# A change to a kernel

A Trainium2 kernel in raw Bass. Each change is traced through the code before it is run; then its result is given, and at the end why.

## The inputs

From the reference program:

~~~python
D_MODEL = 1024
BATCH = 1
SEQ = 1024
DEPTH = 1
CONV_WIDTH = D_MODEL
CONV_K = 3
N_Q_HEADS = 16
N_KV_HEADS = 4
HEAD_DIM = 64
ATTN_WIDTH = N_Q_HEADS * HEAD_DIM
KV_WIDTH = N_KV_HEADS * HEAD_DIM
WINDOW = 128
BLOCK = 128
N_BRANCHES = 2
EPS = 1e-6
NEG_INF = -1e30
IN_SIZES = (CONV_WIDTH, CONV_WIDTH, CONV_WIDTH, CONV_WIDTH,
            ATTN_WIDTH, KV_WIDTH, KV_WIDTH, ATTN_WIDTH,
            N_BRANCHES * D_MODEL)
IN_COLS = sum(IN_SIZES)
SPLIT_POINTS = tuple(int(c) for c in np.cumsum(IN_SIZES)[:-1])
N_MEM = 256
MIX_WIDTH = D_MODEL
POOL_WIDTH = MIX_WIDTH // 2
POOL_GROUPS = 4
POOL_GROUP_DIM = POOL_WIDTH // POOL_GROUPS
POOL_WINDOWS = (2, 4, 8, 16)
GLA_VALUE_WIDTH = MIX_WIDTH - POOL_WIDTH
GLA_KEY_WIDTH = GLA_VALUE_WIDTH // 2
GLA_HEADS = 4
GLA_DK = GLA_KEY_WIDTH // GLA_HEADS
GLA_DV = GLA_VALUE_WIDTH // GLA_HEADS
GLA_GATE_RANK = 16
GLA_GATE_NORMALIZER = 16.0
GLA_CHUNK = 64
OFF_Q = POOL_WIDTH
OFF_K = OFF_Q + GLA_KEY_WIDTH
XATTN_HEADS = 4
def setup_inputs(seed=0):
    out = dict(first_inputs(seed))
    for name, value in second_inputs(seed + 1).items():
        if name != "x":
            out[name + "_2"] = value
    return out
def setup_inputs(seed=0):
    import zlib
    import numpy as np
    out = dict(_drawn_inputs(seed))
    spreads = {}
    factors = {'q_norm_g': 8.0,
     'k_norm_g': 8.0,
     'sinks': 25.643,
     'gate_b': 8.0,
     'gk_b_2': 3.309,
     'gla_norm_w_2': 3.01,
     'norm_xattn_w_2': 8.0,
     'norm_mem_w_2': 7.201,
     'ffn_conv_b_2': 46.766,
     'norm_ffn_w_2': 8.0}
    for name, (base, spread) in spreads.items():
        noise = np.random.default_rng([zlib.crc32(name.encode()), seed]).standard_normal(out[name].shape)
        drawn = base * np.exp(spread * noise) if base else spread * noise
        out[name] = __import__('jax').numpy.asarray(drawn.astype(out[name].dtype))
    for name, factor in factors.items():
        out[name] = (out[name] * factor).astype(out[name].dtype)
    return out
~~~

## The kernel

This version passes the check below. Parts that the changes do not touch are left out, as marked.

~~~python
from contextlib import ExitStack
from itertools import accumulate
import concourse.bass as bass
from concourse import mybir
F32 = mybir.dt.float32
F32R = mybir.dt.float32r
U32 = mybir.dt.uint32
ALU = mybir.AluOpType
ACT = mybir.ActivationFunctionType
AX_X = mybir.AxisListType.X
P = 128
D = 1024
S = 1024
KT = D // P
HALF = 512
NB = S // P
# ... lines 17 to 20 left out
MEM = 256
# ... lines 22 to 25 left out
FF_TILES = FF // P
FF_GROUPS = (8, 8, 6)
# ... lines 28 to 51 left out
T_P = T_WO + 8
T_GL = T_P + 4
T_QK = T_GL + 1
T_V = T_QK + 4
T_R = T_V + 4
T_W2P = T_R + 4
T_WO2 = T_W2P + 8
T_XQ = T_WO2 + 8
# ... lines 60 to 67 left out
X_GROUPS = [(X_DENSE + _n, X_DENSE + _n + 1) for _n in range(16)]
T_XO = T_XQ + len(X_TILES)
T_FF = T_XO + 8
PLAIN = 3
T_DN = T_FF + 2 * PLAIN
T_LAST = T_DN + 8
# ... lines 74 to 80 stand in the diff
PCOL, _at = {}, 0
for _name, _n in PARAM_ROWS:
    PCOL[_name] = _at
    _at += _n
ROWS0 = _at
FFW = ROWS0
# ... lines 87 to 107 left out
def hybrid_then_mixer_kernel(nc, x, norm_g, w_in, conv_w, q_norm_g, k_norm_g, sinks, w_conv_out, w_attn_out,
# ... lines 109 to 113 left out
    with ctx:
# ... lines 115 to 121 left out
        A, B, C, DD, E = (base0 + n * BIG for n in range(5))
        WRING = base0 + 5 * BIG
# ... lines 124 to 131 left out
        whi = [at(f"whi{n}", [P, KT, P], F32R, WRING + (2 + n) * wbytes) for n in range(2)]
        wlo = [at(f"wlo{n}", [P, KT, P], F32R, WRING + (4 + n) * wbytes) for n in range(2)]
# ... lines 134 to 180 left out
        xraw = at("xraw", [P, NB, D], F32, C)
# ... lines 182 to 230 left out
        A, B, C, DD, E = C, DD, E, A, B
# ... lines 232 to 249 left out
        B, C = C, B
        resid = at("resid", [P, KT, S], F32, DD)
# ... lines 252 to 323 left out
        F_KEPT = [*range(8), *range(FF_TILES - FF_GROUPS[-1], FF_TILES)]
        fhi = {n: at(f"ffn_hi{n}", [P, S], F32R, f_at[n // 2] + 4096 * (n % 2)) for n in F_KEPT}
        flo = {n: at(f"ffn_lo{n}", [P, S], F32R, f_at[n // 2] + 8192 + 4096 * (n % 2)) for n in F_KEPT}
# ... lines 327 to 346 left out
        HB = NB // 2
        osq = at("out_square_sums", [P, NB, KT], F32, C + 8 * D)
        osum, oroot, oinv = (at(name, [P, NB], F32, C + 8 * D + 1024 + 32 * n)
# ... lines 350 to 355 left out
        def ps(n):
            return bank[n // 2][:, n % 2, :]
# ... lines 358 to 366 left out
        s_free = sem("acc_free")
# ... lines 368 to 428 left out
        s_fc = sem("out_copied")
        s_store = sem("out_stored")
# ... lines 431 to 496 left out
        s_out_normed = [sem(f"out_normed{n}") for n in range(2)]
        s_out_inverse = sem("out_inverse")
# ... lines 499 to 575 left out
        def _(sp):
# ... lines 577 to 581 left out
            def loads(t0, n, *srcs):
                m = len(srcs)
                with sp.Fori(0, n // m) as i:
                    for j, (w, c, step) in enumerate(srcs):
                        load(m * i + (t0 + j), (t0 + j) % 2, w[:, :, bass.ds(i * step + c, 1), :]
                             .rearrange("p k t n -> p k (t n)"))
# ... lines 588 to 660 left out
            loads(T_P, 4, (w2p, 0, 2), (w2p, 1, 2))
            load(T_GL, T_GL % 2, w2g[:, :, 0, :])
            loads(T_QK, 4, (w2q, 0, 2), (w2q, 1, 2))
            loads(T_V, 4, (w2v, 0, 2), (w2v, 1, 2))
            loads(T_R, 4, (w2r, 0, 2), (w2r, 1, 2))
            for t, w in ((T_W2P, tiles(w_out_2[0, 0:4 * P, :])), (T_WO2, tiles(w_out_2[0, 4 * P:8 * P, :]))):
                loads(t, 8, (w, 0, 2), (w, 1, 2))
            wq, wkv = tiles(xattn_wq_2[0]), tiles(xattn_wkv_2[0])
            for j in range(len(X_TILES) + KT):
                t = T_XQ + j
# ... lines 671 to 700 left out
            def next_pair(p, stored=None, last=False):
                sp.wait_ge(s_as, 4 * p + (AS0 + 4))
                sp.wait_ge(s_alo, 7 * p + (AHI0 + 3))
                if last:
                    load(T_DN, T_DN % 2, wd[:, :, 0, :])
                else:
                    load_gate(p + 1)
                if stored is not None and (not isinstance(p, int) or p):
                    store_f(stored)
                sp.wait_ge(s_alo, 7 * p + (AHI0 + 6))
                if last:
                    load(T_DN + 1, (T_DN + 1) % 2, wd[:, :, 1, :])
                else:
                    load_value(p + 1)
                if isinstance(p, int) and p == 0:
# ... lines 716 to 730 left out
            wd = tiles(ffn_w_down_2[0, 0:8 * P, :])
# ... lines 732 to 740 left out
            load(T_DN + 2, T_DN % 2, wd[:, :, 2, :])
            store_f(FF_TILES - 1)
            load(T_DN + 3, (T_DN + 1) % 2, wd[:, :, 3, :])
            loads(T_DN + 4, 4, (wd, 4, 2), (wd, 5, 2))
            wd1 = tiles(ffn_w_down_2[0, 8 * P:16 * P, :])
            wd = tiles(ffn_w_down_2[0, 16 * P:FF_TILES * P, :])
# ... lines 747 to 749 left out
            sp.wait_ge(s_wlo, T_LAST - 1)
            load_down(0, 0)
            sp.wait_ge(s_wlo, T_LAST)
            load_down(0, 1)
            for p in range(D_PAIRS):
# ... lines 755 to 758 left out
                else:
                    load(T_LAST, T_LAST % 2, wd[:, :, 0, :])
                sp.wait_ge(s_alo, DA0 + 7 * p + 6)
                if p < D_LAST:
                    load_down(p + 1, 1)
# ... lines 764 to 781 stand in the diff
            built.link(pool.memset(ident[:, :], 0.0))
            built.link(pool.affine_select(out=ident[:, :], in_=ident[:, :], compare_op=ALU.not_equal, fill=1.0,
                                          base=0, pattern=[[-1, P]], channel_multiplier=1))
            built.link(pool.memset(eps[:, :], EPS))
            built.link(pool.memset(ones[:, :], 1.0))
# ... lines 787 to 801 left out
            late = [(rows[0:4 * FF_TILES, 1, :], fw[0:4 * FF_TILES, :]),
                    (rows[0:2 * FF_TILES, 2, :], fw[4 * FF_TILES:6 * FF_TILES, :]),
                    (rows[2 * FF_TILES:4 * FF_TILES, 2, :], ffn_conv_b_2.rearrange("a (t n) -> (a t) n", n=P)),
                    (sink[:, :], sinks.broadcast_to([P, HEADS]))]
# ... lines 806 to 811 left out
            def sum_squares(n, f, buf):
                pool.wait_ge(s_sq, f + (8 * n + 1))
                if isinstance(f, int) and f == 0:
# ... lines 815 to 937 left out
            for n in range(4):
                if n:
                    pool.wait_ge(s_back, 16 * n)
                pool.dma_start(resid[:, 2 * n:2 * n + 2, :], spill_v[:, 2 * n:2 * n + 2, :]).then_inc(s_back, 16)
# ... lines 942 to 958 left out
            pool.wait_ge(s_acc, 2 * T_XQ)
# ... lines 960 to 1001 left out
            pool.wait_ge(s_acc, 2 * T_LAST)
# ... lines 1003 to 1009 left out
        def _(pe):
            def each(sem, base):
                return lambda k, h: None if h else (sem, base + k + 1)
            def dense(t, slot, hi, lo, k_tiles=KT, ready=None, free=None):
                pe.wait_ge(s_wlo, t + 1)
                for h in range(2):
                    pe.wait_ge(s_free, 2 * t + (h - 3 if free is None else free[h]))
                    acc = ps(2 * slot + h)
                    for k in range(k_tiles):
                        if ready is not None and ready(k, h) is not None:
                            pe.wait_ge(*ready(k, h))
                        xh, xl = hi[:, k, h * HALF:(h + 1) * HALF], lo[:, k, h * HALF:(h + 1) * HALF]
# ... lines 1022 to 1049 left out
            def turn_x(n):
                h, f = n // KT, n % KT
                pe.wait_ge(s_x[2 * h + f // 4], 16)
                acc = ring_bank(n)
# ... lines 1054 to 1056 left out
            def spread_r(h):
                acc = ring_bank(f"r{h}")
# ... lines 1059 to 1061 left out
            def key_step(t, n):
# ... lines 1063 to 1065 left out
                xh, xl = (x[:, k, h * HALF:(h + 1) * HALF] for x in (xhi, xlo))
# ... lines 1067 to 1169 left out
            def filler(first, end):
                for step in range(first, end):
# ... lines 1172 to 1176 left out
                    xh, xl = (x[:, k, h * HALF:(h + 1) * HALF] for x in (xhi, xlo))
# ... lines 1178 to 1210 left out
            def conv_product(a, b, to, p, q, inc=1):
# ... lines 1212 to 1220 left out
                for k in range(CHK):
                    if p == 0 and b == "t4":
                        pe.wait_ge(s_klo, FORM0 + 12 + k + 1)
                    xh, xl = cform_of(b, k)
# ... lines 1225 to 1255 left out
            def by_k(t, slot, hi, lo, order):
                pe.wait_ge(s_wlo, t + 1)
                pe.wait_ge(s_free, 2 * t - 2)
                for n, k in enumerate(order):
                    for h in range(2):
                        acc = ps(2 * slot + h)
                        xh, xl = hi[:, k, h * HALF:(h + 1) * HALF], lo[:, k, h * HALF:(h + 1) * HALF]
# ... lines 1263 to 1270 left out
            def y_product(a, b, to, p, q, inc=1):
# ... lines 1272 to 1278 left out
                for k in range(CHK):
                    if p == 0 and b in ("b11", "t4", "b22"):
                        pe.wait_ge(s_clo, {"b11": YB11, "t4": YT4, "b22": YB22}[b] + k + 1)
                    xh, xl = yfhi[b][:, k, :], yflo[b][:, k, :]
# ... lines 1283 to 1319 left out
            pe.wait_ge(s_wlo, T_GL + 1)
            for h in range(2):
                pe.wait_ge(s_free, 2 * T_GL + (h - 3))
# ... lines 1323 to 1354 left out
            def last_r_steps(h, steps):
                t, slot = T_W2P - 1, (T_W2P - 1) % 2
                for k in steps:
                    xh, xl = (x[:, k, h * HALF:(h + 1) * HALF] for x in (x2hi, x2lo))
# ... lines 1359 to 1362 left out
            def gla_turn(b):
# ... lines 1364 to 1366 left out
                if b >= 2:
                    pe.wait_ge(s_free, 2 * (T_W2P + b - 2) + 1)
# ... lines 1369 to 1422 left out
            def part(t, h, acc, hi, lo, sem, value, steps=range(4)):
                slot = t % 2
                pe.wait_ge(s_wlo, t + 1)
                for k in steps:
                    pe.wait_ge(sem, value if value else k + 1)
                    xh, xl = hi[:, k, h * HALF:(h + 1) * HALF], lo[:, k, h * HALF:(h + 1) * HALF]
# ... lines 1429 to 1437 left out
            pe.wait_ge(s_wlo, T_W2P)
            pe.wait_ge(s_free, 2 * T_W2P - 5)
            last_r_steps(0, range(KT)).then_inc(s_acc, 1)
            pe.wait_ge(s_gk_used, 8)
            pe.wait_ge(s_free, 2 * T_W2P - 2)
# ... lines 1443 to 1448 left out
            pe.wait_ge(s_free, 2 * T_W2P - 1)
            for b in range(NB):
# ... lines 1451 to 1456 left out
                if b == 2:
                    pe.wait_ge(s_free, 2 * T_W2P)
# ... lines 1459 to 1481 left out
            def mem_tile(t, slot):
                pe.wait_ge(s_wlo, t + 1)
                pe.wait_ge(s_free, 2 * t - 3)
                acc = ps(2 * slot)[:, 0:MEM]
# ... lines 1486 to 1490 left out
            def mem_v_out(t, slot, n):
                h = VO[n][0]
                pe.wait_ge(s_wlo, t + 1)
                pe.wait_ge(s_free, 2 * (T_XQ + X_TILES.index(("v", 2 * h + 1)) + 1))
# ... lines 1495 to 1529 left out
            def x_scores(u):
                h, j = u // 4, u % 4
                if j == 0:
                    for kind in ("q", "k"):
                        pe.wait_ge(s_free, 2 * (T_XQ + X_TILES.index((kind, 2 * h + 1)) + 1))
# ... lines 1535 to 1554 left out
            def first_out(h):
# ... lines 1556 to 1558 left out
                for k in range(KT):
                    if k == 6:
                        pe.wait_ge(s_x_pt_lo, 14 + 2 * h)
                    xh, xl = xphi[:, k, h * HALF:(h + 1) * HALF], xplo[:, k, h * HALF:(h + 1) * HALF]
# ... lines 1563 to 1586 left out
            def form_product(a, b, to, p, q, inc=1):
# ... lines 1588 to 1593 left out
                for k in range(HK):
                    if first and b == "t4":
                        pe.wait_ge(s_xlo, 36 + k + 1)
                    xh, xl = form_of(b, k)
# ... lines 1598 to 1626 left out
            def down_tile(t, slot, n0):
                pe.wait_ge(s_wlo, t + 1)
                for h in range(2):
                    pe.wait_ge(s_free, 2 * t + (h - 3))
                    for k in range(8):
                        pe.wait_ge(s_ffn_lo, n0 + k + 1)
                        xh, xl = fhi[n0 + k][:, h * HALF:(h + 1) * HALF], flo[n0 + k][:, h * HALF:(h + 1) * HALF]
                        pe.matmul(ps(2 * slot + h), whi[slot][:, k, :], xh, start=(k == 0), stop=False)
                        pe.matmul(ps(2 * slot + h), whi[slot][:, k, :], xl, start=False, stop=False)
                        last = pe.matmul(ps(2 * slot + h), wlo[slot][:, k, :], xh, start=False, stop=(k == 7))
                    last.then_inc(s_acc, 1)
            def first_down_tile():
                slot = T_DN % 2
                pe.wait_ge(s_wlo, T_DN + 1)
                for ks in (range(0, 6), range(6, 8)):
                    for h in range(2):
                        for k in ks:
                            pe.wait_ge(s_ffn_lo, k + 1)
                            xh, xl = fhi[k][:, h * HALF:(h + 1) * HALF], flo[k][:, h * HALF:(h + 1) * HALF]
                            pe.matmul(ps(2 * slot + h), whi[slot][:, k, :], xh, start=(k == 0), stop=False)
                            pe.matmul(ps(2 * slot + h), whi[slot][:, k, :], xl, start=False, stop=False)
                            last = pe.matmul(ps(2 * slot + h), wlo[slot][:, k, :], xh, start=False, stop=(k == 7))
# ... lines 1649 to 1654 left out
            def last_down_tile():
                t, slot = T_LAST - 1, (T_LAST - 1) % 2
                pe.wait_ge(s_wlo, t + 1)
                pe.wait_ge(s_free, 2 * t - 2)
                for k in range(8):
                    for h in range(2):
                        xh, xl = fhi[k][:, h * HALF:(h + 1) * HALF], flo[k][:, h * HALF:(h + 1) * HALF]
                        pe.matmul(ps(2 * slot + h), whi[slot][:, k, :], xh, start=(k == 0), stop=False)
                        pe.matmul(ps(2 * slot + h), whi[slot][:, k, :], xl, start=False, stop=False)
                        last = pe.matmul(ps(2 * slot + h), wlo[slot][:, k, :], xh, start=False, stop=(k == 7))
# ... lines 1665 to 1669 left out
            def down_product(a, b, to, p, q, inc=1):
# ... lines 1671 to 1673 left out
                if p == 0 and to == "x":
                    pe.wait_ge(s_free, 2 * T_LAST - 2)
                if p == 1 and to == "x":
                    pe.wait_ge(s_free, 2 * T_LAST)
                for k in range(CHK):
                    if p == 0 and b in ("b11", "t4", "b22"):
                        pe.wait_ge(s_clo, {"b11": DB11, "t4": DT4, "b22": DB22}[b] + k + 1)
                    xh, xl = dfhi[b][:, k, :], dflo[b][:, k, :]
                    pe.matmul(o, dahi[a][:, k, :], xh, start=(k == 0 and not onto), stop=False, skip_group_check=True)
                    pe.matmul(o, dahi[a][:, k, :], xl, start=False, stop=False, skip_group_check=True)
# ... lines 1684 to 1700 left out
                pe.wait_ge(s_cp, DCP + 3 * p + 3)
                down_product("a22", "t4", "y", p, q, 2 if last else 1)
                pe.wait_ge(s_c, DC + 5 * p + 1)
                down_product("s4", "b22", "z", p, q)
            down_product("a11", "b11", "x", 0, 0)
# ... lines 1706 to 1735 stand in the diff
                    pe.wait_ge(s_c, DC + 5 * (D_LAST - 1 + n) + 4)
# ... lines 1737 to 1743 stand in the diff
                pairs = (C_PAIRS if t >= T_YB else 0) + (Y_PAIRS if t >= T_WO else 0) + (FORM_PAIRS if t >= T_DN else 0) \
                    + (D_PAIRS if t >= T_LAST else 0)
# ... lines 1746 to 1752 stand in the diff
                act.wait_ge(s_w[slot], i * (8 * m) + 16 * (t0 // 2 + 1 + C_PAIRS + Y_PAIRS))
                act.wait_ge(s_acc, i * (2 * m) + 2 * (t0 - 1))
                act.activation(whi[slot][:, :, :], wraw[slot][:, :, :], ACT.Copy).then_inc(s_whi, 1)
            def root(n):
                act.wait_ge(s_sum, 8 * (n + 1))
                act.activation(sphi[:, :], ssum[:, :], ACT.Copy).then_inc(s_ssp, 1)
                for h in range(2):
                    act.wait_ge(s_ms, 2 * n + h + 1)
                    act.activation(ps(4 + h), ps(4 + h), ACT.Sqrt, bias=eps[:, 0:1], scale=1.0 / D)\
# ... lines 1762 to 1781 left out
            def x_square(b):
# ... lines 1783 to 1786 left out
                act.activation(sq[0][:, :], xraw[:, b, :], ACT.Square, accum_out=xss[:, b:b + 1]).then_inc(s_sq, 1)
            for n in range(2 * KT):
                h, f = n // KT, n % KT
                half = slice(h * HALF, (h + 1) * HALF)
                acc = ps(4 + ring.index(n) % 4)
                g = PCOL["norm_g"] + f
                act.wait_ge(s_xt, n + 1)
                last = act.activation(xhi[:, f, half], acc, ACT.Copy, scale=pcol[:, g:g + 1])
                if n % 2 and n < KT:
                    last = act.activation(xt32[:, f, half], acc, ACT.Copy)
# ... lines 1797 to 1801 left out
                if n == KT + 3 or n == 2 * KT - 1:
                    b = n - KT - 3
                    act.wait_ge(s_sq, b + 4)
                    act.activation(xroot[:, b:b + 4], xss[:, b:b + 4], ACT.Sqrt, bias=eps[:, 0:1],
                                   scale=1.0 / D).then_inc(s_rs, 1)
            act.wait_ge(s_acc, 3)
            split(2, 0)
            for t in range(2):
                act.wait_ge(s_free, 3 + t)
                act.activation(rk[t][:, :], kraw[:, t, :], ACT.Square).then_inc(s_ksq, 1)
# ... lines 1812 to 1819 left out
            def q_square(n, h):
# ... lines 1821 to 1824 left out
                act.activation(qsq[n % 2][:, h * HALF:(h + 1) * HALF], ps(2 * (t % 2) + h), ACT.Square)\
# ... lines 1826 to 1843 left out
            def query_root(i):
                act.wait_ge(s_qvar, i + 1)
                part = rq[:, :, i, :, :].rearrange("p b h s -> p b (h s)")
                act.activation(part, part, ACT.Sqrt, bias=eps[:, 0:1], scale=1.0 / DH).then_inc(s_qrs, 1)
# ... lines 1848 to 1851 left out
            zeros = ident[:, :].rearrange("p (a n) -> p a n", a=1).broadcast_to([P, KV, P])
            for t in range(2, T_F):
# ... lines 1854 to 1860 left out
                if t == 2:
                    for n in range(4):
                        act.wait_ge(s_kms, n + 1)
                        act.activation(rk[n // 2][:, (n % 2) * HALF:(n % 2 + 1) * HALF], ps(4 + n), ACT.Sqrt,
                                       bias=eps[:, 0:1], scale=1.0 / DH).then_inc(s_krs, 1)
# ... lines 1866 to 1893 left out
            def exps(u, par):
                act.wait_ge(s_neg, u + 1)
                for hh in range(4):
                    act.activation(Sx[par][:, hh, :], Sx[par][:, hh, :], ACT.Exp, bias=nm[par][:, hh:hh + 1],
                                   accum_out=sums[par][:, hh:hh + 1])
# ... lines 1899 to 1984 left out
            def conv_tap(b):
# ... lines 1986 to 1991 left out
                act.activation(tv[:, :], cu2[:, 0, 0:S], ACT.Copy, scale=pcol[:, c:c + 1]).then_inc(s_tap0, 1)
# ... lines 1993 to 2084 left out
            def gate_tanh(n):
# ... lines 2086 to 2088 left out
                act.activation(g, g, ACT.Tanh, scale=0.5, bias=hgb[:, c:c + 1]).then_inc(s_gt, 1)
# ... lines 2090 to 2205 left out
            def residual(n, t0, hi, g):
                with act.Fori(0, 4) as i:
                    for j in range(2):
# ... lines 2209 to 2211 left out
                        act.activation(hi[:, bass.ds(f, 1), :], resid[:, bass.ds(f, 1), :], ACT.Copy,
                                       scale=pcol[:, bass.ds(f + g, 1)]).then_inc(s_xhi, 1)
                        hold(act, s_sum, f + (8 * n - 1))
                        act.activation(sq[j][:, :].rearrange("p (a n) -> p a n", a=1), resid[:, bass.ds(f, 1), :],
                                       ACT.Square).then_inc(s_sq, 1)
# ... lines 2217 to 2222 left out
            act.wait_ge(s_free, 2 * (T_GL + 1))
# ... lines 2224 to 2231 left out
            def gate_exps(m):
# ... lines 2233 to 2236 left out
                for h in range(2):
# ... lines 2238 to 2241 left out
                    act.activation(ghalf[:, :], gsum[:, half], ACT.Exp, scale=1.0 / 16).then_inc(s_gk_exp, 1)
                    act.wait_ge(s_gk_used, n + 1)
                    act.activation(ghalf[:, :], gsum[:, half], ACT.Exp, scale=-1.0 / 16)
                    act.activation(gk[:, m, half], gk[:, m, half], ACT.Exp, scale=1.0 / 16).then_inc(s_gk_exp, 1)
# ... lines 2246 to 2283 left out
            def gla_root(b):
# ... lines 2285 to 2287 left out
                act.activation(groot[:, :], bank[2][:, 0, 2 * P:2 * P + 4], ACT.Sqrt, bias=eps[:, 0:1],
                               scale=1.0 / P).then_inc(s_gla_o_root, 1)
# ... lines 2290 to 2317 left out
            for h in range(4):
                last = act.activation(gdlo[:, h, :], ident[:, :], ACT.Copy, scale=ginvlo[:, h:h + 1])
# ... lines 2320 to 2323 left out
            for f in range(KT):
# ... lines 2325 to 2327 left out
                act.dma_start(spill_v[:, f, :], resid[:, f, :]).then_inc(s_x3_stored, 16)
                act.activation(x3hi[:, f, :], resid[:, f, :], ACT.Copy, scale=pcol[:, c:c + 1]).then_inc(s_xhi, 1)
                act.wait_ge(s_sum, f + 15)
                act.activation(sq[f % 2][:, :], resid[:, f, :], ACT.Square).then_inc(s_sq, 1)
            def x_q_hi(j, h):
                t, n = T_XQ + j, X_TILES[j][1]
                act.wait_ge(s_acc, 2 * t + h + 1)
                act.activation(xqhi[:, n, h * HALF:(h + 1) * HALF], ps(2 * (t % 2) + h), ACT.Copy).then_inc(s_xq_hi, 1)
            def x_tile(j):
                kind, n = X_TILES[j]
                t, slot = T_XQ + j, (T_XQ + j) % 2
# ... lines 2339 to 2361 left out
            for a in range(2):
                act.activation(R[:, :], mraw[:, a, :], ACT.Square, accum_out=stats[:, a:a + 1])\
                    .then_inc(s_mem_squared, 1)
                act.wait_ge(s_mem_squared, a + 1)
            act.activation(stats[:, 2:4], stats[:, 0:2], ACT.Sqrt, bias=eps[:, 0:1], scale=1.0 / D)\
                .then_inc(s_mem_squared, 1)
            split(T_XQ + 2, T_XQ % 2)
            x_q_hi(0, 1)
            act.wait_ge(s_ms, 6)
            act.activation(xroot3[:, :], ps(4)[:, 0:NB], ACT.Sqrt, bias=eps[:, 0:1], scale=1.0 / D).then_inc(s_rs, 2)
            act.wait_ge(s_mem_inverse, 2)
            for a in range(2):
                act.activation(mraw[:, a, :], mraw[:, a, :], ACT.Copy, scale=stats[:, 4 + a:5 + a])\
                    .then_inc(s_mem_scaled, 1)
            x_tile(1)
            for c in range(4):
                act.wait_ge(s_mem_turned, c + 1)
                for f in range(2 * c, 2 * c + 2):
                    last = act.activation(mthi[:, f, :], ps(4 + c)[:, (f % 2) * MEM:(f % 2 + 1) * MEM], ACT.Copy,
                                          scale=pcol[:, PCOL["norm_mem_w_2"] + f:PCOL["norm_mem_w_2"] + f + 1])
# ... lines 2382 to 2385 left out
            def x_exps(u):
# ... lines 2387 to 2390 left out
                for a in range(2):
                    b = 2 * j + a
                    last = act.activation(xsx[j % 2][:, a, :], ps(4 + j % 2)[:, a * MEM:(a + 1) * MEM], ACT.Exp,
                                          bias=nm[j % 2][:, a:a + 1], scale=xpos[:, b:b + 1],
                                          accum_out=sums[j % 2][:, a:a + 1])
# ... lines 2396 to 2403 left out
            def x3_back(h):
                if h:
                    act.wait_ge(s_x3_back, 16 * h)
                act.dma_start(resid[:, 2 * h:2 * h + 2, :], spill_v[:, 2 * h:2 * h + 2, :]).then_inc(s_x3_back, 16)
# ... lines 2408 to 2418 left out
            x_exps(4 * XHEADS - 1)
            x3_back(XHEADS - 1)
            x_turned_hi(4 * XHEADS - 2)
            split(T_XO + 1, (T_XO + 1) % 2)
            x_turned_hi(4 * XHEADS - 1)
# ... lines 2424 to 2445 stand in the diff
                first = isinstance(p, int) and p == 0
                src = {"a11": wraw[G0][:, 0:HK, :], "a12": wraw[G0][:, HK:KT, :], "a22": wraw[G1][:, HK:KT, :]}.get(name)
                if src is None:
                    ready = {"s1": 1, "s2": 2, "s4": 3, "s3": 4}
                    act.wait_ge(s_as, 4 * p + (AS0 + ready[name]))
# ... lines 2451 to 2465 left out
                elif name == "a11":
                    act.wait_ge(s_m, M0 + 1 if isinstance(p, int) and p == 1 else 7 * p + (M0 - 8))
# ... lines 2468 to 2473 left out
            def form_term(k, h):
                if k:
                    act.wait_ge(s_braw, BRAW0 + 4 * k - (0 if h else 3))
                act.activation(bx[h][:, :], resid[:, k, h * HALF:(h + 1) * HALF], ACT.Copy, scale=gain(k))\
# ... lines 2478 to 2488 left out
            def tap0(n, u, dst, c):
                if n is not None and (not isinstance(n, int) or n):
# ... lines 2491 to 2494 left out
                act.activation(dst[:, :], u[:, 0:S], ACT.Identity, bias=pcol[:, cut(n + (c + FFW + 6 * FF_TILES), 1)],
                               scale=pcol[:, cut(n + (c + FFW), 1)]).then_inc(s_tap0, 1)
# ... lines 2497 to 2520 left out
            def y_begin(p, q):
                act.wait_ge(s_m, M0 + 1 if isinstance(p, int) and p == 0 else 7 * p + (M0 - 1))
                if not isinstance(p, int) or p >= 2:
                    act.wait_ge(s_c, 4 * p + (R0 - 6))
                act.activation(ps(FORM_BANKS[q]["y"]), ps(FORM_BANKS[q]["x"]), ACT.Copy).then_inc(s_cp, 1)
            def copy_v(p, q, last=False):
                act.wait_ge(s_m, 7 * p + (M0 + (2 if last else 3)))
                if not isinstance(p, int) or p:
                    act.wait_ge(s_c, 4 * p + (R0 - 1))
                act.activation(vb[:, :], ps(FORM_BANKS[q]["y"]), ACT.Copy).then_inc(s_cp, 1)
            def copy_u3(p, q, last=False):
                act.wait_ge(s_m, 7 * p + (M0 + (4 if last else 5)))
                act.wait_ge(s_tap, 2 * p + (TAP0 + 2 * PLAIN - (0 if isinstance(p, int) and p == 0 else 1)))
                act.activation(uv[:, 2 + HALF:2 + S], ps(FORM_BANKS[q]["y"]), ACT.Copy).then_inc(s_cp, 1)
            def f_hi(n):
                o = n if n < 8 else n - N_LAST + 8
                act.wait_ge(s_x[o % 4], 16 * (o // 4 + 2))
                act.activation(fhi[n][:, :], fraw[n][:, :], ACT.Copy).then_inc(s_ffn_hi, 1)
# ... lines 2539 to 2612 left out
            def down_weight_hi(name, p):
# ... lines 2614 to 2621 left out
                if p == 0:
                    if name == "a11":
                        act.wait_ge(s_conv_stored, DST + 16 * CHK)
                    if name == "a12":
                        act.wait_ge(s_acc, 2 * T_LAST)
# ... lines 2627 to 2635 left out
            def down_y_begin(p, q):
                act.wait_ge(s_m, DM + (7 * p - 1 if p else 1))
                if p == 1:
                    act.wait_ge(s_free, 2 * T_LAST)
# ... lines 2640 to 2673 left out
            def down_step(p, q):
                down_weight_hi("s4", p)
                if p == D_LAST:
# ... lines 2677 to 2683 left out
                    split(T_LAST, T_LAST % 2)
# ... lines 2685 to 2687 left out
                    split(T_LAST + 1, (T_LAST + 1) % 2)
# ... lines 2689 to 2698 left out
                down_weight_hi("s1", p + 1)
                down_weight_hi("a12", p + 1)
                down_weight_hi("s2", p + 1)
                down_copy_u3(p, q)
                down_weight_hi("s3", p + 1)
                down_y_begin(p + 1, 1 - q)
# ... lines 2705 to 2712 stand in the diff
                if n == KT + 1:
                    result_root(0)
                if n == KT + 2:
# ... lines 2716 to 2731 stand in the diff
                    return
                dve.tensor_tensor(wlo[slot][:, 0:n, :], wraw[slot][:, 0:n, :], whi[slot][:, 0:n, :].bitcast(F32),
                                  ALU.subtract).then_inc(s_wlo, 1)
            def evac(t, h, slot, dst, parts=(0, P), bank_at=None):
                dve.wait_ge(s_acc, 2 * t + (h + 1))
                lo, hi = parts
                acc = ps(2 * slot + h if bank_at is None else bank_at)
                ins = dve.tensor_tensor(dst, acc[lo:hi, :], R[lo:hi, h * HALF:(h + 1) * HALF], ALU.mult)
# ... lines 2740 to 2754 left out
            def first_lower(n):
                h, f = n // KT, n % KT
                half = slice(h * HALF, (h + 1) * HALF)
                acc = ps(4 + ring.index(n) % 4)
                g = PCOL["norm_g"] + f
                dve.wait_ge(s_xh0, n + 1)
                dve.scalar_tensor_tensor(out=xlo[:, f, half], in0=acc, scalar=pcol[:, g:g + 1],
                                         in1=xhi[:, f, half].bitcast(F32), op0=ALU.mult, op1=ALU.subtract)\
                    .then_inc(s_xl0, 1)
                if n % 2 == 0 or n >= KT:
                    dve.tensor_copy(xt32[:, f, half], acc).then_inc(s_xc, 1)
            def first_diag(h):
                dve.wait_ge(s_rs, h + 1)
                blocks = slice(4 * h, 4 * h + 4)
                order.link(dve.reciprocal(xinv[:, blocks], xroot[:, blocks]))
                dve.tensor_tensor(xdiag[:, h, :, :], ident[:, :].rearrange("p (a n) -> p a n", a=1)
                                  .broadcast_to([P, 4, P]), xinv[:, blocks].rearrange("p (b a) -> p b a", a=1)
                                  .broadcast_to([P, 4, P]), ALU.mult).then_inc(s_sum, 4)
# ... lines 2773 to 2830 left out
            def query_var(i):
                dve.wait_ge(s_qsum_t, i + 1)
                sums_i = ps(SUM_BANKS[i])[:, 0:NB * 8].rearrange("p (b s h) -> p b h s", b=NB, s=2)
                for s in range(2):
                    last = dve.tensor_tensor(rq[:, :, i, :, s], sums_i[:, :, :, s],
                                             xinv2[:, :].rearrange("p (b a) -> p b a", a=1).broadcast_to([P, NB, 4]),
                                             ALU.mult)
                last.then_inc(s_qvar, 1)
            def query_inverse(i):
                dve.wait_ge(s_qrs, i + 1)
                part = rq[:, :, i, :, :].rearrange("p b h s -> p b (h s)")
                order.link(dve.reciprocal(part, part))
                order.link(dve.tensor_scalar(part, part, float(DH) ** -0.5, None, ALU.mult))
            def value_lo(c):
                dve.wait_ge(s_v, c + 1)
                blocks = vst[:, 1 + 2 * c:3 + 2 * c, :, :]
                dve.tensor_tensor(blocks[:, :, :, DH:P], ps(V_BANKS[c]).rearrange("p (b g n) -> p b g n", b=2, g=KV),
                                  blocks[:, :, :, 0:DH].bitcast(F32), ALU.subtract).then_inc(s_vlo, 1)
# ... lines 2849 to 3404 left out
            for h in range(2):
                evac(T_GL, h, T_GL % 2, glow[:, h * HALF:(h + 1) * HALF], (0, 32)).then_inc(s_free, 1)
# ... lines 3407 to 3480 left out
            evac(T_W2P - 1, 0, (T_W2P - 1) % 2, r32[:, 3, 0:HALF]).then_inc(s_free, 1)
# ... lines 3482 to 3506 left out
            def gla_diag(b):
# ... lines 3508 to 3523 left out
                dve.tensor_tensor(gdlo[:, :, :], eye, ginvlo[:, :].rearrange("p (h a) -> p h a", a=1)
                                  .broadcast_to([P, 4, P]), ALU.mult).then_inc(s_gla_diag, 1)
# ... lines 3526 to 3543 left out
            def add_result(t, f, h, acc):
                dve.wait_ge(s_acc, 2 * t + (h + 1))
                r = resid[:, f, h * HALF:(h + 1) * HALF]
                dve.tensor_tensor(r, acc, r, ALU.add).then_inc(s_free, 1)
# ... lines 3548 to 3550 left out
            evac(T_W2P - 1, 1, (T_W2P - 1) % 2, r32[:, 3, HALF:S]).then_inc(s_free, 1)
# ... lines 3552 to 3907 left out
            def down_weight_sum(name, p):
# ... lines 3909 to 3911 left out
                if name == "s1":
# ... lines 3913 to 3915 left out
                    else:
                        dve.wait_ge(s_acc, 2 * (T_LAST - 1))
                    ins = dve.tensor_tensor(to, a21, a22, ALU.add)
                if name == "s2":
# ... lines 3920 to 3922 left out
                    else:
                        dve.wait_ge(s_acc, 2 * T_LAST)
# ... lines 3925 to 3948 left out
            def z_add(p, q):
                dve.wait_ge(s_m, DM + 7 * p + (3 if p == D_LAST else 2))
                r = resid[:, 2 * p + 1, HALF:S]
                dve.tensor_tensor(r, ps(DBANKS[q]["z"]), r, ALU.add).then_inc(s_c, 1)
            def v_add(p):
                dve.wait_ge(s_cp, DCP + 3 * p + 2)
                r = resid[:, 2 * p, HALF:S]
                dve.tensor_tensor(r, vb[:, :], r, ALU.add).then_inc(s_c, 1)
            def u_add(p):
                dve.wait_ge(s_cp, DCP + 3 * p + 3)
                dve.wait_ge(s_c, DC + 5 * p + 1)
                r = resid[:, 2 * p + 1, HALF:S]
                dve.tensor_tensor(r, du3[:, :], r, ALU.add).then_inc(s_c, 1)
            def xy_add(p, q):
                dve.wait_ge(s_m, DM + 7 * p + 7)
                r = resid[:, 2 * p:2 * p + 2, 0:HALF]
                dve.tensor_tensor(r, bank[DBANKS[q]["x"] // 2][:, :, :], r, ALU.add).then_inc(s_c, 1)
            def z_last(p, q):
                dve.wait_ge(s_m, DM + 7 * p + 8)
                dve.wait_ge(s_c, DC + 5 * p + 4)
                r = resid[:, 2 * p, HALF:S]
# ... lines 3970 to 3991 left out
            def down_step(p, q):
# ... lines 3993 to 3995 left out
                if p == D_LAST:
# ... lines 3997 to 3999 left out
                    split(T_LAST, T_LAST % 2)
                    f_lo(N_LAST + 2)
                    f_lo(N_LAST + 3)
                    split(T_LAST + 1, (T_LAST + 1) % 2)
# ... lines 4004 to 4022 left out
                down_weight_lo("s2", p + 1)
                down_weight_lo("s3", p + 1)
                xy_add(p, q)
                down_weight_lo("a22", p + 1)
            for p in range(D_PAIRS):
# ... lines 4028 to 4045 stand in the diff
                dve.wait_ge(s_fc, KT * (h + 1))
            def result_norm(b, part=slice(0, D)):
# ... lines 4048 to 4065 stand in the diff
                if n == KT:
                    result_sum(0)
                if n == KT + 1:
                    result_inverse(0)
# ... lines 4070 to 4081 stand in the diff
        'norm_xattn_w_2', 'norm_mem_w_2', 'xattn_wq_2', 'xattn_wkv_2', 'xattn_wo_2', 'norm_ffn_w_2', 'ffn_w_up_2',
        'ffn_conv_w_2', 'ffn_conv_b_2', 'ffn_w_down_2', 'norm_final_w_2']
_OUTS = [((1, 1024, 1024), 'float32')]
def kernel(**inputs):
    import numpy as _np
# ... lines 4087 to 4101 left out
~~~

## The check

Each version is built for the chip and then run in the instruction-level simulator with its race detector on. The run must end, and the outputs must be finite and agree with the reference within bounds. A version can fail by a data race, a semaphore race, a deadlock, NaN or inf, wrong values, a read of memory that it has not written, or a refusal by the build. The simulator fills memory that was never written with NaN and refuses most reads of bytes that still belong to an earlier tile.

## Change 1, to the kernel above

~~~diff
--- before.py
+++ after.py
@@ -74,7 +74,9 @@
 D_PAIRS = KT // 2
 FORM_PAIRS = FF_TILES - PLAIN
 WEIGHT_ORDER = ("a11", "s1", "a12", "s2", "s3", "a22", "s4")
-T_END = T_LAST + 16
+PASSES = ((0, 4), (4, 2), (6, 2))
+PARTS = KT * len(PASSES)
+T_END = T_LAST + PARTS
 PARAM_ROWS = [("norm_g", 8), ("conv_w", 24), ("gate_b", 16), ("norm_mix_w_2", 8), ("pool_scale_2", 4),
               ("gk_b_2", 2), ("gla_norm_w_2", 1), ("norm_xattn_w_2", 8), ("norm_mem_w_2", 8),
               ("norm_ffn_w_2", 8)]
@@ -764,18 +766,18 @@
                 else:
                     load(T_LAST + 1, (T_LAST + 1) % 2, wd[:, :, 1, :])
             loads(T_LAST + 2, 6, (wd, 2, 2), (wd, 3, 2))
-            loads(T_LAST + 8, 8, (wd, 0, 2), (wd, 1, 2))
+            for n in range(1, len(PASSES)):
+                loads(T_LAST + KT * n, KT, (wd, 0, 2), (wd, 1, 2))
             out_v = out[0].rearrange("(b p) d -> p b d", p=P)
-            for b in range(NB):
-                if b == HB:
-                    for n in range(2):
-                        part = slice(n * HALF, (n + 1) * HALF)
-                        sp.wait_ge(s_out_normed[0], 3 + n)
-                        sp.dma_start(out_v[:, b, part], y[:, b, part]).then_inc(s_store, 16)
-                else:
-                    sp.wait_ge(s_out_normed[b % 2], 5 if b == 6 else b // 2 + 1)
-                    sp.dma_start(out_v[:, b, :], y[:, b, :]).then_inc(s_store, 16)
-            sp.wait_ge(s_store, 16 * (NB + 1))
+            for b in range(NB - 2):
+                sp.wait_ge(s_out_normed[b % 2], b // 2 + 1)
+                sp.dma_start(out_v[:, b, :], y[:, b, :]).then_inc(s_store, 16)
+            for n in range(2):
+                part = slice(n * HALF, (n + 1) * HALF)
+                for b in range(NB - 2, NB):
+                    sp.wait_ge(s_out_normed[b % 2], HB + n)
+                    sp.dma_start(out_v[:, b, part], y[:, b, part]).then_inc(s_store, 16)
+            sp.wait_ge(s_store, 16 * (NB + 2))
         @block.gpsimd
         def _(pool):
             built = Tally(pool, s_const)
@@ -1706,30 +1708,30 @@
             for p in range(D_PAIRS):
                 down_step(p, p % 2)
             def turn_result(n):
-                h, f = n // KT, n % KT
-                pe.wait_ge(s_free, 2 * (T_LAST + n) + (1 if n == 2 * KT - 1 else 2))
+                (b0, blocks), f = PASSES[n // KT], n % KT
+                pe.wait_ge(s_free, 2 * (T_LAST + n) + (1 if n == PARTS - 1 else 2))
                 if n >= 4:
                     pe.wait_ge(s_fc, n - 3)
-                for j in range(HB):
-                    b = HB * h + j
-                    if n == 2 * KT - 1 and j == 2:
+                for j in range(blocks):
+                    b = b0 + j
+                    if n == PARTS - 1 and j == 1:
                         pe.wait_ge(s_free, 2 * (T_LAST + n) + 2)
                     last = pe.transpose(ps(4 + n % 4)[:, j * P:(j + 1) * P], resid[:, f, b * P:(b + 1) * P],
                                         ident[:, :])
                 last.then_inc(s_ft, 1)
             def last_steps(n):
-                t, h, slot = T_LAST + n, n // KT, (T_LAST + n) % 2
+                (b0, blocks), slot = PASSES[n // KT], (T_LAST + n) % 2
+                acc, tokens = ps(2 * slot + n // KT % 2)[:, 0:blocks * P], slice(b0 * P, (b0 + blocks) * P)
                 for k in range(FF_GROUPS[-1]):
                     m = FF_TILES - FF_GROUPS[-1] + k
                     if n % KT == 0:
                         pe.wait_ge(s_ffn_lo, 8 + k + 1)
-                    xh, xl = fhi[m][:, h * HALF:(h + 1) * HALF], flo[m][:, h * HALF:(h + 1) * HALF]
-                    pe.matmul(ps(2 * slot + h), whi[slot][:, k, :], xh, start=(k == 0), stop=False)
-                    pe.matmul(ps(2 * slot + h), whi[slot][:, k, :], xl, start=False, stop=False)
-                    last = pe.matmul(ps(2 * slot + h), wlo[slot][:, k, :], xh, start=False,
-                                     stop=(k == FF_GROUPS[-1] - 1))
+                    xh, xl = fhi[m][:, tokens], flo[m][:, tokens]
+                    pe.matmul(acc, whi[slot][:, k, :], xh, start=(k == 0), stop=False)
+                    pe.matmul(acc, whi[slot][:, k, :], xl, start=False, stop=False)
+                    last = pe.matmul(acc, wlo[slot][:, k, :], xh, start=False, stop=(k == FF_GROUPS[-1] - 1))
                 last.then_inc(s_acc, 2)
-            for n in range(2 * KT):
+            for n in range(PARTS):
                 pe.wait_ge(s_wlo, T_LAST + n + 1)
                 pe.wait_ge(s_free, 2 * (T_LAST + n) - 2)
                 if n < 2:
@@ -1737,7 +1739,7 @@
                 last_steps(n)
                 if n:
                     turn_result(n - 1)
-            turn_result(2 * KT - 1)
+            turn_result(PARTS - 1)
         @block.scalar
         def _(act):
             def split(t, slot):
@@ -1746,7 +1748,7 @@
                 act.wait_ge(s_w[slot], 16 * (t // 2 + 1 + pairs))
                 if t >= 2:
                     act.wait_ge(s_acc, 2 * (t - 1))
-                n, m = 4 if T_W2P <= t < T_XQ else KT, 16 if t == T_GL else P
+                n, m = 4 if T_W2P <= t < T_XQ else FF_GROUPS[-1] if t >= T_LAST else KT, 16 if t == T_GL else P
                 act.activation(whi[slot][:, 0:n, 0:m], wraw[slot][:, 0:n, 0:m], ACT.Copy).then_inc(s_whi, 1)
             def split_at(i, m, t0):
                 slot = t0 % 2
@@ -2424,22 +2426,23 @@
             act.wait_ge(s_vo_stored[1], VO0 + 128)
             residual(3, T_XO, x4hi, PCOL["norm_ffn_w_2"])
             def square_result(n):
-                h, f = n // KT, n % KT
+                (b0, blocks), f = PASSES[n // KT], n % KT
                 act.wait_ge(s_ft, n + 1)
                 if n >= 2:
                     act.wait_ge(s_out_squared, n - 1)
-                for j in range(HB):
+                for j in range(blocks):
                     last = act.activation(ojunk[:, HB * (n % 2) + j, :], ps(4 + n % 4)[:, j * P:(j + 1) * P],
-                                          ACT.Square, accum_out=osq[:, HB * h + j, f:f + 1])
+                                          ACT.Square, accum_out=osq[:, b0 + j, f:f + 1])
                 last.then_inc(s_out_squared, 1)
             def result_root(h):
-                blocks = slice(HB * h, HB * h + HB)
+                blocks = slice(PASSES[h][0], sum(PASSES[h]))
                 act.wait_ge(s_out_summed, h + 1)
                 act.activation(oroot[:, blocks], osum[:, blocks], ACT.Sqrt, bias=eps[:, 0:1], scale=1.0 / D)\
                     .then_inc(s_krs, 1)
-            def result_norm(b):
-                act.wait_ge(s_out_inverse, b // HB + 1)
-                act.activation(y[:, b, :], y[:, b, :], ACT.Copy, scale=oinv[:, b:b + 1]).then_inc(s_out_normed[1], 1)
+            def result_norm(b, part=slice(0, D)):
+                act.wait_ge(s_out_inverse, 1 if b < HB else b // 2)
+                act.activation(y[:, b, part], y[:, b, part], ACT.Copy, scale=oinv[:, b:b + 1])\
+                    .then_inc(s_out_normed[1], 1)
             root(3)
             def weight_hi(name, p, free=None):
                 n = WEIGHT_ORDER.index(name)
@@ -2705,8 +2708,8 @@
                 down_weight_hi("a22", p + 1)
             for p in range(D_PAIRS):
                 down_step(p, p % 2)
-            for n in range(2 * KT):
-                if n + 2 < 2 * KT:
+            for n in range(PARTS):
+                if n + 2 < PARTS:
                     split(T_LAST + n + 2, (T_LAST + n) % 2)
                 if n:
                     square_result(n - 1)
@@ -2716,16 +2719,22 @@
                     result_norm(1)
                 if n == KT + 3:
                     result_norm(3)
-            square_result(2 * KT - 1)
-            result_root(1)
-            result_norm(5)
-            result_norm(7)
+                if n == 2 * KT + 1:
+                    result_root(1)
+                if n == 2 * KT + 2:
+                    result_norm(5)
+            square_result(PARTS - 1)
+            result_root(2)
+            result_norm(7, slice(0, HALF))
+            result_norm(7, slice(HALF, D))
         @block.vector
         def _(dve):
             order = Tally(dve, s_dve)
             def split(t, slot):
                 dve.wait_ge(s_whi, t + 1)
                 n = 4 if isinstance(t, int) and T_W2P <= t < T_XQ else KT
+                if isinstance(t, int) and t >= T_LAST:
+                    n = FF_GROUPS[-1]
                 if isinstance(t, int) and t == T_GL:
                     dve.tensor_tensor(whi[slot][:, :, 16:32], wraw[slot][:, :, 0:16],
                                       whi[slot][:, :, 0:16].bitcast(F32), ALU.subtract).then_inc(s_wlo, 1)
@@ -4028,18 +4037,18 @@
                 down_step(p, p % 2)
             z_last(D_LAST, D_LAST % 2)
             def scale_result(n):
-                h, f = n // KT, n % KT
+                (b0, blocks), f = PASSES[n // KT], n % KT
                 dve.wait_ge(s_out_squared, n + 1)
-                dve.tensor_tensor(y[:, HB * h:HB * h + HB, f * P:(f + 1) * P],
-                                  ps(4 + n % 4).rearrange("p (b n) -> p b n", b=HB),
+                dve.tensor_tensor(y[:, b0:b0 + blocks, f * P:(f + 1) * P],
+                                  ps(4 + n % 4)[:, 0:blocks * P].rearrange("p (b n) -> p b n", b=blocks),
                                   gfin[:, f * P:(f + 1) * P].rearrange("p (a n) -> p a n", a=1)
-                                  .broadcast_to([P, HB, P]), ALU.mult).then_inc(s_fc, 1)
+                                  .broadcast_to([P, blocks, P]), ALU.mult).then_inc(s_fc, 1)
             def result_sum(h):
-                blocks = slice(HB * h, HB * h + HB)
+                blocks = slice(PASSES[h][0], sum(PASSES[h]))
                 dve.wait_ge(s_out_squared, KT * (h + 1))
                 dve.tensor_reduce(osum[:, blocks], osq[:, blocks, :], AX_X, ALU.add).then_inc(s_out_summed, 1)
             def result_inverse(h):
-                blocks = slice(HB * h, HB * h + HB)
+                blocks = slice(PASSES[h][0], sum(PASSES[h]))
                 dve.wait_ge(s_krs, h + 5)
                 dve.reciprocal(oinv[:, blocks], oroot[:, blocks]).then_inc(s_out_inverse, 1)
                 dve.wait_ge(s_out_inverse, h + 1)
@@ -4048,18 +4057,18 @@
                 dve.tensor_scalar(y[:, b, part], y[:, b, part], oinv[:, b:b + 1], None, ALU.mult)\
                     .then_inc(s_out_normed[0], 1)
             dve.wait_ge(s_gk_loaded, 80)
-            for n in range(2 * KT):
-                h, f = n // KT, n % KT
+            for n in range(PARTS):
+                (b0, blocks), f = PASSES[n // KT], n % KT
                 tt, sl = T_LAST + n, (T_LAST + n) % 2
                 dve.wait_ge(s_acc, 2 * tt + 2)
-                r = resid[:, f, h * HALF:(h + 1) * HALF]
-                if n < 2 * KT - 1:
-                    dve.tensor_tensor(r, ps(2 * sl + h), r, ALU.add).then_inc(s_free, 2)
+                r = resid[:, f, b0 * P:(b0 + blocks) * P]
+                acc = ps(2 * sl + n // KT % 2)
+                if n < PARTS - 1:
+                    dve.tensor_tensor(r, acc[:, 0:blocks * P], r, ALU.add).then_inc(s_free, 2)
                 else:
-                    for part in (slice(0, 2 * P), slice(2 * P, HALF)):
-                        dve.tensor_tensor(r[:, part], ps(2 * sl + h)[:, part], r[:, part], ALU.add)\
-                            .then_inc(s_free, 1)
-                if n + 2 < 2 * KT:
+                    for part in (slice(0, P), slice(P, 2 * P)):
+                        dve.tensor_tensor(r[:, part], acc[:, part], r[:, part], ALU.add).then_inc(s_free, 1)
+                if n + 2 < PARTS:
                     split(tt + 2, sl)
                 if n:
                     scale_result(n - 1)
@@ -4070,12 +4079,16 @@
                     result_norm(0)
                 if n == KT + 2:
                     result_norm(2)
-            result_sum(1)
-            scale_result(2 * KT - 1)
-            result_inverse(1)
-            result_norm(4, slice(0, HALF))
-            result_norm(4, slice(HALF, D))
-            result_norm(6)
+                if n == 2 * KT:
+                    result_sum(1)
+                if n == 2 * KT + 1:
+                    result_inverse(1)
+                    result_norm(4)
+            result_sum(2)
+            scale_result(PARTS - 1)
+            result_inverse(2)
+            result_norm(6, slice(0, HALF))
+            result_norm(6, slice(HALF, D))
 N_PAR, N_PAR2 = len(PARAM_ROWS), 3 + 1 + 4
 _INS = ['x', 'norm_g', 'w_in', 'conv_w', 'q_norm_g', 'k_norm_g', 'sinks', 'w_conv_out', 'w_attn_out', 'gate_b', 'w_out',
         'mem_2', 'norm_mix_w_2', 'w_in_2', 'pool_w_2', 'pool_scale_2', 'gk_w2_2', 'gk_b_2', 'gla_norm_w_2', 'w_out_2',
~~~

### Trace

1. The hunks in order.
- Constants: `PASSES = ((0, 4), (4, 2), (6, 2))`, `PARTS = 24`, `T_END = T_LAST + 24`.
- SP: `loads` runs for pass 1 and pass 2. Stores become six whole blocks and four halves, on `s_out_normed`, `s_store`.
- PE: `turn_result` and `last_steps` take token ranges of 512, 256 and 256 columns, using `ps(0..3)` and `ps(4..7)`, `s_free`, `s_fc`, `s_ft`, `s_acc`.
- ACT `split`: 6 k-tiles from `T_LAST` on. `square_result`, `result_root` and `result_norm` go by pass, on `osq`, `osum`, `oroot`, `y`. The loop runs 24 times with new calls at 17 and 18.
- DVE: `split` takes 6 k-tiles. `scale_result`, `result_sum`, `result_inverse` and the add loop go by pass, with new calls at 16 and 17 and a new tail.

2. Weight loads. `loads(T_LAST + KT * n, KT, (wd, 0, 2), (wd, 1, 2))` runs for n=1 and 2, 4 Fori trips of two loads each, giving tiles T_LAST+8..15 and T_LAST+16..23. `wd` is rows 16P to 22P, six k-tiles, columns 0..7 again. With `T_LAST + 2` for six tiles and the two single loads, 24 tiles are loaded. ACT waits for `16 * (t // 2 + 1 + pairs)`, one load per slot per two tiles, and `pairs` is constant past T_LAST, so the counts continue. The body of `load` is left out. It is called with the same form of arguments, only a larger t.

3. Do 6 k-tiles suffice in `split`? The ACT expression parses as `(4 if .. else (6 if t >= T_LAST else KT)), (16 if ..)`, so n=6, m=128. DVE has n=6 and writes `wlo[:, 0:6]`. `last_steps` reads `k in range(FF_GROUPS[-1])`, 0..5. Every byte read has been written by this tile's split. The down tiles that read k=6,7 have t<T_LAST and keep KT. Closed.

4. Accumulator banks. The bank is `2*slot + n // KT % 2`: offset 0 in pass 0, 1 in pass 1, 0 in pass 2. DVE uses `ps(2 * sl + n // KT % 2)`, the same. PE waits `s_free >= 2*(T_LAST+n) - 2`, the value after the add of n-2. For n=16, that is the add of tile 14, same slot. The bank it now writes was last read at n=6, long before. n=18 reuses n=16's bank after its add. Each bank holds one group with its own `start`, so the zero region, which the Trainium skill's page on PSUM gives as the whole bank by quadrants, clears no open neighbour. Outputs of 256 fp32 columns fit one bank.

5. Operands. `fhi[m]` is [P, S]; tokens are 0:512, 512:768 and 768:1024. `acc[:, 0:256]` matches. `mem_tile` already writes a 256-column accumulator, and nothing in the slice is odd or misaligned.

6. `s_free` counts. Tiles n<23 add 2 each; n=23 adds 1 and 1 for `slice(0, P)` and `slice(P, 2 * P)`. `turn_result(23)` waits 2*(T_LAST+23)+1, then +2 before j=1. Block 6 is the first 128 columns of r and block 7 the second. The value before the first half is 2*(T_LAST+23), so the wait is not met early. Closed.

7. Transposed banks. `turn_result(n)` fills `ps(4 + n % 4)` after `s_fc >= n-3`, meaning `scale_result(n-4)` is done. ACT squares after `s_ft >= n+1`; DVE scales after `s_out_squared >= n+1`. At n=8: s_fc 5, scale of 4 done. At n=23: s_fc 20, scale of 19 done, bank 7. The engines never share a bank at once. In passes 1 and 2 only 256 columns are transposed, and both readers take j<2 or `0:blocks * P`. No unwritten columns are read.

8. Shapes on DVE: `ps(..)[:, 0:256]` rearranged to [P,2,128], y[:, 4:6, ..] or y[:, 6:8, ..], and gfin broadcast to [P,2,P]. One PSUM input only. The ACT junk index is 4*(n%2)+j, at most 7, and `square_result` waits `s_out_squared >= n-1` before reusing a half. `osq[:, b0 + j, f]` covers blocks 0..7 and f 0..7 exactly once.

9. Sums and roots. `result_sum(1)` is at DVE n=16 after `scale_result(15)`, and waits for 16 squares. `result_root(1)` on ACT n=17 waits `s_out_summed >= 2`. `result_inverse(1)` at DVE n=17 waits `s_krs >= 6`: four earlier increments plus two roots. For h=2, 7 is reached by `result_root(2)`. Its wait `s_fc >= 8*(h+1)` is 16 of 17 issued at n=17, and 24 after `scale_result(23)`. Both are reachable.

10. Can the new calls form a cycle? At ACT n=17, `split(T_LAST+19)` needs tile 17 finished. PE tile 17 needs `s_wlo >= T_LAST+18`, given by DVE at n=15, and `s_free` of tile 15. `square_result(16)` needs `turn_result(16)`, which needs DVE's add of 16 and s_fc 13. `result_root(1)` needs `result_sum(1)`, which DVE issues at n=16 and which needs only squares up to 15, done by ACT at n=16. Then DVE n=17: add of 17, split 19 (ACT already issued it), scale of 16, inverse. ACT n=18 needs tile 18: wlo from DVE n=16, free of tile 16. `result_norm(5)` then waits `s_out_inverse >= 2`, from DVE n=17, which needs nothing of ACT n=18. No cycle.

11. At the end, ACT squares 23, DVE's `result_sum(2)` waits 24 squares, ACT's root waits 3 sums, DVE scales 23 and inverts. ACT `result_norm(7, ..)` waits `7 // 2 = 3` inverses; b=5 waits 2; b=1 and 3 wait 1. All match passes.

12. Is y complete when ACT scales it? `y[:, 5]` is written by scales 8..15 and the inverse's reciprocal comes after scale 16 on DVE. `y[:, 7]` is written by scales 16..23, with the last just before `result_inverse(2)`. The Trainium skill's page on PSUM gives VectorE's queue as strict FIFO, and the reciprocal is a later datapath instruction whose completion signals. DVE's own reads of y follow the explicit `s_fc` wait and the `s_out_inverse` wait. Closed.

13. Stores. DVE increments `s_out_normed[0]` for 0, 2, 4, 6a, 6b, giving 1..5; ACT increments `[1]` for 1, 3, 5, 7a, 7b, giving 1..5. SP waits b//2+1 for b<6: 1,1,2,2,3,3. Then for n=0 it waits 4 on both, n=1 waits 5 on both. Halves match the part order. The stores number 6+4=10, and the final wait is 16*10. While a half is stored, the engines write only the other half.

14. Residual rows. Adds in pass 1 touch columns 512:768, pass 2 768:1024; each column is added once per f. `z_last` and earlier DVE adds to 512:1024 precede them by at least eight tiles and semaphore round trips through PE. Transposes read only after the matching add. PE reads of pass 1 columns do not overlap DVE's pass 2 writes.

15. Placement of `y`, `gfin` and `ojunk` is in left-out lines; no tensor grows, and y's blocks 4..7 are written at step n>=8 as earlier, never sooner. `fhi`/`flo` are read eight tiles longer. Besides the adds to `resid` and the weight loads and splits, SBUF writes up to then are to `y`, `osq`, `osum`, `oroot`, `oinv` and junk, all already live beside them while pass 1 of the old loop read them.

16. Weighing. No fault was found in counts, banks, shapes or cyclic waits. The riskiest new access is ACT's `result_norm(5)` in the middle of the loop, closed by `act.wait_ge(s_out_inverse, 1 if b < HB else b // 2)` after `result_inverse(1)`. Remaining doubt lies in the unseen `load` body and uses of `T_END`. The forecast is a pass.

Verdict before the run: it passes the check (chance of passing: 88 in 100).

### Result

The version passed the check. It also gave the right result on a Trainium2 chip.

## Why change 1 passed

A near version read memory that it had not written, or went out of bounds:

~~~text
RuntimeError: Attempt to read data for sbuf tensor whi1_52 (id: 10) accessed memory that's potentially conflicting with
  - d_s1_lo_358 (line 131, 
~~~

From that version to this one:

~~~diff
--- before.py
+++ after.py
@@ -2734,4 +2734,6 @@
                 dve.wait_ge(s_whi, t + 1)
                 n = 4 if isinstance(t, int) and T_W2P <= t < T_XQ else KT
+                if isinstance(t, int) and t >= T_LAST:
+                    n = FF_GROUPS[-1]
                 if isinstance(t, int) and t == T_GL:
                     dve.tensor_tensor(whi[slot][:, :, 16:32], wraw[slot][:, :, 0:16],
~~~

The easiest place to break is the agreement between the two engines that split a weight tile. From `T_LAST` on, ACT converts only six k-tiles: `FF_GROUPS[-1] if t >= T_LAST` gives n = 6, so `whi[slot][:, 0:n, 0:m]` leaves k-tiles 6 and 7 unwritten by that split. DVE then forms `wlo` from `whi` over its own n. The line `if isinstance(t, int) and t >= T_LAST: n = FF_GROUPS[-1]` makes that 6 as well, and `last_steps` reads only `range(FF_GROUPS[-1])`, k = 0 to 5.

The near version lacks just those two DVE lines. There n stays `KT` = 8, and DVE reads k-tiles 6 and 7 of `whi`, which ACT no longer writes. The message refuses a read of `whi1` because the bytes conflict with `d_s1_lo`. The two versions differ only in the extent of this DVE subtract, so it is the refused reader, and the bytes are in those two k-tiles. By its name `d_s1_lo` is likely a down-product weight form laid over the ring; its placement is left out. In the kernel before the change, ACT wrote all eight k-tiles and so reclaimed them before DVE read.

The deciding rule comes from the stated check and the message: most reads of an earlier tensor's bytes under a new name are refused in the simulator until those bytes are rewritten under it.

The trace in hindsight. The forecast was right. Step 3 decided it: it set ACT's n = 6, DVE's n = 6 and the PE range 0 to 5 side by side and found every byte read to be written by the same tile's split. It did not foresee which tensor lay beneath. Recounted: 24 tiles, `s_free` thresholds, `s_fc` 5 at n = 8 and 20 at n = 23, `s_krs` 6 and 7, five increments on each `s_out_normed`, ten stores. Step 2 left the body of `load` open and step 15 rested on left-out placements of `y`, `gfin` and `ojunk`; step 16 also left the uses of `T_END` open. The passing run settles these for this program in the simulator, and the chip gave the right result.

To carry over. When one engine's write of a reused buffer is narrowed, check that every later reader of that buffer on the other engines is narrowed to the same extent for the same tiles, even where the extra results would go unused.
